# A change to a kernel

A Trainium2 kernel in raw Bass. Each change is traced through the code before it is run; then its result is given, and at the end why.

## The inputs

From the reference program:

~~~python
D_MODEL = 1024
BATCH = 1
SEQ = 256
DEPTH = 2
N_A_LAYERS = DEPTH // 2
N_B_LAYERS = DEPTH - N_A_LAYERS
HEAD_DIM = 64
RWKV_HEADS = D_MODEL // HEAD_DIM
DECAY_LORA = 64
AAA_LORA = 64
GATE_LORA = 160
ATTN_HEADS = D_MODEL // HEAD_DIM
KV_HEADS = 4
GROUP = ATTN_HEADS // KV_HEADS
WINDOW = 128
BLOCK = 128
D_FF = 2816
CONV_WIDTH = 3
RMS_EPS = 1e-6
GN_EPS = 64e-5
NEG_INF = -1e30
N_MIXERS = 2
CHUNK = 128
GMLP_WIDTH = 2 * D_MODEL
GMLP_GROUPS = 8
GMLP_GROUP_DIM = GMLP_WIDTH // GMLP_GROUPS
FOX_HEAD_DIM = 64
FOX_HEADS = D_MODEL // FOX_HEAD_DIM
FOX_WIDTH = FOX_HEADS * FOX_HEAD_DIM
Q_BLOCK = 128
D_FF_2 = 4 * D_MODEL
N_GMLP = (DEPTH + 1) // 2
N_FOX = DEPTH // 2
LN_EPS = 1e-5
_drawn_inputs = setup_inputs
def setup_inputs(seed=0):
    out = dict(first_inputs(seed))
    for name, value in second_inputs(seed + 1).items():
        if name != "x":
            out[name + "_2"] = value
    return out
def setup_inputs(seed=0):
    import zlib
    import numpy as np
    out = dict(_drawn_inputs(seed))
    spreads = {}
    factors = {'w_decay1': 8.0,
     'w_decay2': 8.0,
     'sinks': 5.565,
     'conv_b': 3.408,
     'gmlp_ln_g_2': 8.0,
     'gmlp_ln_b_2': 8.0,
     'fox_q_g_2': 30.947,
     'fox_k_g_2': 33.54,
     'mix_norm_g_2': 5.824,
     'mlp_norm_g_2': 3.805}
    for name, (base, spread) in spreads.items():
        noise = np.random.default_rng([zlib.crc32(name.encode()), seed]).standard_normal(out[name].shape)
        drawn = base * np.exp(spread * noise) if base else spread * noise
        out[name] = __import__('jax').numpy.asarray(drawn.astype(out[name].dtype))
    for name, factor in factors.items():
        out[name] = (out[name] * factor).astype(out[name].dtype)
    return out
~~~

## The kernel

This version passes the check below. Parts that the changes do not touch are left out, as marked.

~~~python
from contextlib import ExitStack
import concourse.bass as bass
from concourse import mybir
ACT = mybir.ActivationFunctionType
ALU = mybir.AluOpType
F32 = mybir.dt.float32
F32R = mybir.dt.float32r
AXX = mybir.AxisListType.X
P = 128
T = 256
NT = T // P
D = 1024
# ... lines 13 to 18 left out
NPG = 2048 // 256
# ... lines 20 to 35 left out
def weight_stream(A):
# ... lines 37 to 73 left out
    phase("gu", [u(gin, 256 * p) for p in range(NPG)])
    phase("gd", [d(A["gmlp_w_out_2"][0], 256 * p) for p in range(NPG)])
# ... lines 76 to 97 left out
def build(nc, A, out):
# ... lines 99 to 105 left out
    with ExitStack() as ctx:
# ... lines 107 to 710 left out
        def _(pe):
# ... lines 712 to 1121 left out
            for g in range(NPG):
# ... lines 1123 to 1125 left out
            mu_, md, HP0 = unit0(at["gu"]), unit0(at["gd"]), 2 * NP1
            vg = S(G_V, 4096).rearrange("p (n c) -> p n c", c=2048)
            wst = S(G_W, 1024).rearrange("p (g t) -> p g t", t=P)
            def gate_up(p):
# ... lines 1130 to 1133 left out
                for j in range(2):
                    u_unit(pe, mu_ + 2 * p + j, bank(4 + p % 4, T, T * j), xn_hi, xn_lo)
# ... lines 1136 to 1146 left out
            def gate_down(q):
                pe.wait_ge(hlo_done, HP0 + q + 1)
                if q == 0:
                    pe.wait_ge(act_done, HP0 + NPG)
                h, l = hid(xm_hi, q % 3), hid(xm_lo, q % 3)
                if q == NPG - 1:
                    d_last_pair(pe, md + 2 * q, h, l, 4)
                    return
                for j in range(2):
                    d_unit(pe, md + 2 * q + j, h[:, j, :], l[:, j, :], q == 0 and j == 0, False, base=4)
            for p in range(NPG - 1):
# ... lines 1158 to 1160 left out
            gate_up(NPG - 1)
            spatial(2)
            spatial(3)
            for q in range(NPG):
                gate_down(q)
                if q + 4 < NPG:
                    spatial(q + 4)
            def mlp(l, split):
                m0, HP0 = unit0(at[f"mlp{l}"]), 2 * NP1 + NPG + l * NP2
# ... lines 1170 to 1247 left out
        def _(act):
            nxt = [0]
            def upto(m):
                while nxt[0] < m:
                    split_hi(act, nxt[0])
                    nxt[0] += 1
# ... lines 1254 to 1503 left out
                    whole(2, i)
                for q, ends in FFN_TAIL:
                    taps(q)
                    split_all(split_hi, act, m0, ends[0])
                    gelu(q)
                    if q == NP1 - 1:
                        warm(ACT.Sqrt)
                    split_all(split_hi, act, m0, ends[1])
                    hid_hi(q)
                    nxt[0] = split_all(split_hi, act, m0, ends[2])
            conv_ffn(0)
            boundary(2, unit0(at["kvd"]), 1)
            split_x(2, 3, V_KVG, xm_hi)
            split_x(3, 3, V_NORM + 32, xn_hi)
            m = unit0(at["kvd"])
            upto(m + 6)
            act.wait_ge(unit_done, m + 4)
            kdup = S(W_KD, 1024).rearrange("p (n g r c) -> p n g r c", g=4, r=2, c=HD)
            for tok in range(NT):
                k_tok = bank(4 + tok, 256).rearrange("p (g c) -> p g c", c=HD)
                A_(kdup[:, tok, :, :, :], k_tok.unsqueeze(2).to_broadcast([P, 4, 2, HD]), ACT.Copy)\
                    .then_inc(kdup_done, 1)
                A_(S(W_V + 256 * tok, 256), bank(4 + tok, 256, 256), ACT.Copy).then_inc(v_done, 1)
                act.sem_inc(proj_done, 1)
                proj_q[0] += 1
            def swa_keys():
                for b in range(2):
                    act.wait_ge(kt_ps, b + 1)
                    kz = S(W_KZ).rearrange("p (g u t) -> p g u t", u=2, t=T)
                    A_(kz[0:64, 2 * b:2 * b + 2, 0, :], f3(bank(b))[0:64], ACT.Copy).then_inc(kz_done, 1)
            proj("q", f3(S(W_Q)), scale=SCALE, between=swa_keys)
            warm(ACT.Exp)
            def attention(a, name, fox):
                N0, m0 = 16 * a, unit0(at[name])
                st = S(AT_ST, 160).rearrange("p (h k) -> p h k", k=10)
                def half_hi(s):
                    for b in range(2):
                        act.wait_ge(att_ot, 4 * a + 2 * s + b + 1)
                        f = 4 * s + 2 * b
                        A_(xn_hi[:, f:f + 2, :], f3(bank(2 * s + b)), ACT.Copy).then_inc(att_ohi, 1)
                for h in range(H):
                    act.wait_ge(att_nm, N0 + h + 1)
                    pt = att_P(h)
                    if not fox:
                        A_(st[:, h, 8:10], st[:, h, 2:4], ACT.Exp, bias=S(AT_SINK, H)[:, h:h + 1])
                    A_(pt[:, 0:128], pt[:, 0:128], ACT.Exp, bias=st[:, h, 2:3], scale=-1.0,
                       accum_out=st[:, h, 4:5])
                    A_(pt[:, 128:384], pt[:, 128:384], ACT.Exp, bias=st[:, h, 3:4], scale=-1.0,
                       accum_out=st[:, h, 5:6]).then_inc(att_exp, 1)
                    if h == 2:
                        upto(m0 + 3)
                half_hi(0)
                upto(m0 + 4)
                half_hi(1)
                warm(ACT.Sqrt)
                ends(name)
            attention(0, "ao", False)
            boundary(3, unit0(at["ffn1"]), 2, 4)
            split_x(4, 4, V_NORM + 48)
            warm(ACT.Gelu_apprx_tanh)
            conv_ffn(1)
            boundary(4, unit0(at["gv"]), 3)
            split_x(5, 5, V_MIX)
            warm(ACT.Gelu_apprx_tanh)
            m = unit0(at["gv"])
            vg = S(G_V, 4096).rearrange("p (n c) -> p n c", c=2048)
            for h in range(2):
                upto(m + 8 * h + 11)
                act.wait_ge(unit_done, m + 8 * h + 8)
                for tok in range(NT):
                    A_(vg[:, tok, 1024 * h:1024 * h + 1024], acc(tok, base=4 - 4 * h), ACT.Gelu_apprx_tanh,
                       accum_out=stat[:, 16 + 2 * tok + h:17 + 2 * tok + h]).then_inc(gv_done, 1)
            mu_, md, HP0 = unit0(at["gu"]), unit0(at["gd"]), 2 * NP1
            upto(mu_ + 4)
            act.wait_ge(gvar_done, 1)
            for tok in range(NT):
                A_(S((C_A, G_U + 2048)[tok], 2048), vg[:, tok, :], ACT.Square, bias=stat[:, 20 + tok:21 + tok],
                   accum_out=stat[:, 22 + tok:23 + tok]).then_inc(gsq_done, 1)
                upto(mu_ + 5 + tok)
            act.wait_ge(gsq_done, 2)
# ... lines 1584 to 1590 stand in the diff
                gate_act(q)
            warm(ACT.Sqrt)
            def gate_hi(q):
                act.wait_ge(prod_done, HP0 + q + 1)
                if q >= 3:
                    act.wait_ge(unit_done, md + 2 * q - 4)
                A_(hid(xm_hi, q % 3), S(C_H, 512).rearrange("p (f t) -> p f t", t=T), ACT.Copy).then_inc(hhi_done, 1)
            gate_hi(0)
            gate_act(NPG - 1)
            gate_hi(1)
            for q in range(NPG):
                upto(md + min(2 * q + 5, 2 * NPG + 1))
                if q + 2 < NPG:
                    gate_hi(q + 2)
            def mlp(l):
                m0, HP0 = unit0(at[f"mlp{l}"]), 2 * NP1 + NPG + l * NP2
                def relu(q, i=None):
                    m = m0 + 2 if q == 0 else m0 + 4 * q - (2 if q == NP2 - 1 else 0)
                    act.wait_ge(unit_done, (0 if i is None else 12 * i) + m)
                    if q >= 1 or i is not None:
                        act.wait_ge(prod_done, (0 if i is None else 3 * i) + HP0 + q)
                    A_(S(C_A, 512), bank(4 + q % 3), ACT.Relu).then_inc(act_done, 1)
                def hid_hi(q, i=None):
                    act.wait_ge(prod_done, (0 if i is None else 3 * i) + HP0 + q + 1)
                    if q >= 3 or i is not None:
                        act.wait_ge(unit_done, (0 if i is None else 12 * i) + m0 + 4 * q - 6)
                    A_(hid(xm_hi, q % 3), S(C_H, 512).rearrange("p (f t) -> p f t", t=T), ACT.Copy)\
                        .then_inc(hhi_done, 1)
                def whole(p, i=None):
                    u0 = m0 + 2 + 4 * (p - 1)
                    relu(p - 1, i)
                    hid_hi(p - 1, i)
                    for k in range(3, 7):
                        split_hi(act, u0 + k, i)
                upto(m0 + 5)
                with act.Fori(0, 4) as i:
                    for p in (1, 2, 3):
                        whole(p, i)
                for q, units in MLP_TAIL:
                    relu(q)
                    hid_hi(q)
                    nxt[0] = split_all(split_hi, act, m0, units)
            boundary(5, unit0(at["mlp0"]))
            split_x(6, 6, V_MLP)
            mlp(0)
            boundary(6, unit0(at["fk"]))
            split_x(7, 7, V_MIX + 8)
            mk, mq, mg, mv, mo = (unit0(at[n]) for n in ("fk", "fq", "fg", "fv", "fo"))
            def head_squares(m, base):
                act.wait_ge(unit_done, m + 8)
                for tok in range(NT):
                    A_(S(F_V + D * tok, D), acc(tok, base=base), ACT.Square).then_inc(fsq_done, 1)
            def head_rms(which):
                act.wait_ge(fss_done, 2 * which + 2)
                o = 64 * which
                A_(sm[:, o + 32:o + 64], sm[:, o:o + 32], ACT.Sqrt, bias=epsc[:, 0:1], scale=1.0 / HD)\
                    .then_inc(frms_done, 1)
            def head_half(which, b0, dst, g):
                for b in range(4):
                    act.wait_ge(ft_ps, 4 * which + b + 1)
                    A_(fox_z(dst)[0:64, 2 * b:2 * b + 2, 0, :], f3(bank(b0 + b))[0:64], ACT.Copy, scale=g[0:64, :])\
                        .then_inc(fz_done, 1)
            upto(mk + 8)
            act.wait_ge(flog_ps, 1)
            z, t1 = S(F_T2, T)[0:H, :], S(F_T1, T)[0:H, :]
            bf = S(F_BF, 1)[0:H, :]
            A_(z, bank(0, T)[0:H, :], ACT.Identity, bias=bf)
            A_(t1, bank(0, T)[0:H, :], ACT.Abs, bias=bf).then_inc(flog_ev, 1)
            upto(mq + 2)
            head_squares(mk, 4)
            upto(mq + 4)
            head_rms(0)
            upto(mq + 8)
            act.wait_ge(kz_built, 2)
            head_half(0, 4, F_KZ, col(V_FK))
            upto(mg + 2)
            act.wait_ge(fss_done, 2)
            head_squares(mq, 0)
            upto(mg + 4)
            head_rms(1)
            act.wait_ge(flog_ev, 1)
            step(A_(t1, t1, ACT.Exp, scale=-1.0))
            A_(t1, t1, ACT.Ln, bias=1.0).then_inc(flog_act, 1)
            upto(mg + 8)
            head_half(1, 0, F_QZ, fqs)
            upto(mv + 2)
            act.wait_ge(unit_done, mg + 8)
            for tok in range(NT):
                A_(S(F_G + D * tok, D), acc(tok, base=4), ACT.Sigmoid).then_inc(fgate_done, 1)
            warm(ACT.Exp)
            upto(mo + 2)
            act.wait_ge(unit_done, mv + 8)
# ... lines 1683 to 1689 left out
        def _(dve):
            nxt = [0]
            def upto(m):
                while nxt[0] < m:
                    split_lo(dve, nxt[0])
                    nxt[0] += 1
# ... lines 1696 to 2189 left out
            mu_, md, HP0 = unit0(at["gu"]), unit0(at["gd"]), 2 * NP1
            vg = S(G_V, 4096).rearrange("p (n c) -> p n c", c=2048)
            for tok in range(NT):
                upto(mu_ + 4 + tok)
# ... lines 2194 to 2198 left out
            for tok in range(NT):
                upto(mu_ + 6 + tok)
# ... lines 2201 to 2203 left out
            upto(md + 1)
# ... lines 2205 to 2214 left out
            upto(md + 3)
            gate(1)
            for q in range(NPG):
                upto(md + min(2 * q + 5, 2 * NPG + 1))
                if q + 2 < NPG:
                    gate(q + 2)
            add_out(5, unit0(at["mlp0"]), 4)
            def mlp(l):
                m0, HP0 = unit0(at[f"mlp{l}"]), 2 * NP1 + NPG + l * NP2
# ... lines 2224 to 2323 left out
~~~

## The check

Each version is built for the chip and then run in the instruction-level simulator with its race detector on. The run must end, and the outputs must be finite and agree with the reference within bounds. A version can fail by a data race, a semaphore race, a deadlock, NaN or inf, wrong values, a read of memory that it has not written, or a refusal by the build. The simulator fills memory that was never written with NaN and refuses most reads of bytes that still belong to an earlier tile. The race detector takes semaphore waits and drains, with what follows from them, as order. Queue order serves between TensorE's matmuls and transposes, except in the row-tile case below; on another engine it does not order a compute instruction's write after an earlier compute instruction's read, whatever the distance. It also counts as data races, when nothing orders them, two engines on one PSUM bank and 32-partition quadrant, reads included; two matmuls from different row tiles of one tiling mode into one bank and quadrant; and two Pool instructions in which different Q7 cores both read or both write the same 16 partitions, the cores being counted from each operand's start partition. A wait on an engine's compute instruction covers its earlier compute instructions. Most reads of SBUF or PSUM bytes last written under another tensor's name are refused, padding included.

## Change 1, to the kernel above

~~~diff
--- before.py
+++ after.py
@@ -1584,7 +1584,7 @@
             A_(stat[:, 24:26], stat[:, 22:24], ACT.Sqrt, bias=epsc[:, 2:3], scale=1.0 / 2048).then_inc(gstd_done, 1)
             warm(ACT.Gelu_apprx_tanh)
             def gate_act(q):
-                upto(mu_ + 2 * q + 5)
+                upto(mu_ + 2 * q + (5 if q < NPG - 1 else 4))
                 act.wait_ge(unit_done, mu_ + 2 * q + 2)
                 A_(S(G_U + 512 * q, 512), bank(4 + q % 4), ACT.Gelu_apprx_tanh).then_inc(act_done, 1)
             for q in range(NPG - 1):
~~~

### Trace

1. The diff has one hunk, in the ScalarE program's `gate_act(q)`. The argument of `upto` stays `mu_ + 2 * q + 5` for q below `NPG - 1` and becomes `mu_ + 2 * q + 4` for q = `NPG - 1`. It touches the schedule of `split_hi` on the weight units. No buffer, bank, operand or semaphore increment is added, removed or resized; one `split_hi` call moves later.

2. Numbers. `NPG = 2048 // 256` = 8. `gate_up(p)` consumes units `mu_ + 2 * p + j`, so phase "gu" holds 16 units, and `phase("gd", ...)` follows it directly. Hence md = mu_ + 16. The ScalarE `upto(m)` runs `split_hi` for every unit index below m, each once, in order.

3. The ScalarE trips. q = 0 gives `upto(mu_ + 5)`, q = 3 gives `upto(mu_ + 11)`, q = 6 gives `upto(mu_ + 17)` = `upto(md + 1)`, all as before. For q = 7 the old call was `upto(mu_ + 19)` = `upto(md + 3)`; the new one is `upto(mu_ + 18)` = `upto(md + 2)`. Unit md + 2 is therefore no longer split at this point. The next call is `upto(md + min(2 * q + 5, 2 * NPG + 1))` at q = 0, which is `upto(md + 5)` and splits units md + 2, md + 3 and md + 4.

4. Is any unit lost? The last trip gives min(19, 17) = 17, so `upto(md + 17)` as before. `nxt` catches up at q = 0, so the set of units and their order on ScalarE are unchanged. No unit goes unsplit in program text.

5. Does `gate_act(7)` itself still get what it waits for? It has `act.wait_ge(unit_done, mu_ + 2 * q + 2)`, that is mu_ + 16. TensorE needs gate units mu_ + 14 and mu_ + 15 for `gate_up(NPG - 1)`; both were split by `upto(md + 1)` at q = 6. That wait does not depend on unit md + 2, so the late split does not block it.

6. What stands between `gate_act(NPG - 1)` and the late split? The lines are `gate_act(NPG - 1)`, `gate_hi(1)`, then the loop with `upto(md + 5)`. `gate_hi(1)` begins with `act.wait_ge(prod_done, HP0 + q + 1)`, that is HP0 + 2. So unit md + 2 gets its `split_hi` only after `prod_done` reaches HP0 + 2.

7. Who brings `prod_done` to HP0 + 2? The second gate product is `gate(1)` on VectorE, whose body is left out. Its place is printed: `upto(md + 3)` and then `gate(1)`. VectorE's `upto` runs `split_lo(dve, nxt[0])`, so before `gate(1)` it must finish issuing `split_lo` for unit md + 2. VectorE's preceding call is `upto(md + 1)`, so units md + 1 and md + 2 are split in this very call.

8. Does `split_lo` of a unit need `split_hi` of the same unit? Both bodies are left out. The names, and the paired `xn_hi`, `xn_lo` operands, show a value split into a rounded high part and its remainder, and a remainder cannot be formed before the high part exists. The two schedules support this: ScalarE stands at md + 1 before `gate_hi(0)`, with VectorE `upto(md + 1)` before the first gate; at q = 0 both use md + 5 before gate 2. The old md + 3 matched VectorE's `upto(md + 3)` exactly.

9. The cycle. ScalarE waits in `gate_hi(1)` for `prod_done` >= HP0 + 2. VectorE, in `upto(md + 3)`, waits in `split_lo` for the high half of unit md + 2. That half comes from `split_hi` in ScalarE's `upto(md + 5)`, behind the blocked wait. The Trainium skill, in its overview of the architecture, gives each engine its own instruction stream, joined to others only by semaphores; a wait placed ahead in that stream holds the split behind it. The skill's PSUM page also calls the ScalarE and VectorE queues strict FIFO.

10. Can TensorE break the cycle? `gate_down(0)` waits on `hlo_done` HP0 + 1 and `act_done` HP0 + 8; it may run with units md and md + 1. Its completion raises `unit_done`, but supplies neither the high half of unit md + 2 nor the second product. `gate_down(1)` needs that unit and the second hidden pair, so it stops as well.

11. Other hazards of the move: the split at `upto(md + 5)` would write the same places later, in the same order, so no new overlap arises ahead of the stall.

12. Forecast: the cycle of step 9 is met on every schedule, provided `split_lo` waits for its own unit's `split_hi`, the only unseen link. The run should stop with ScalarE, VectorE and then TensorE waiting for ever.

Verdict before the run: it deadlocks (chance of passing: 4 in 100).

### Result

The version deadlocked.

~~~text
DeadlockException: Deadlock detected!
simulate(): machine quiescent with 7 timeline(s) still parked — deadlock:
  Core 0: DVE waits for ACT, ACT waits for DVE.
  The program has branches, so an instruction said to be still to come may never run.
  Core 0: DVE is stuck at I-12811 (TensorTensor, kernel.py:401): hi_done (Sem106) is 218 and must be >= 219. ACT I-10483 (Activation, kernel.py:394) would add 1, but comes 2 instructions after I-10480, where ACT is stuck; 109 more instructions would add to it.
  Core 0: ACT is stuck at I-10480 (Activation, kernel.py:1597): prod_done (Sem184) is 23 and must be >= 24. DVE I-12817 (TensorTensor, kernel.py:2212) would add 1, but comes 3 instructions after I-12811, where DVE is stuck; 20 more instructions would add to it.
  Core 0: PE is stuck at I-6399 (EventSemaphore, just before kernel.py:411): hlo_done (Sem186) is 23 and must be >= 24. DVE I-12819 (TensorTensor, kernel.py:2085) would add 1, but comes 4 instructions after I-12811, where DVE is stuck; 20 more instructions would add to it.
  Core 0: SP is stuck at I-342 (DMACopy, kernel.py:534): lo_done (Sem107) is 218 and must be >= 220. DVE I-12811 (TensorTensor, kernel.py:401) would add 1, but DVE is stuck at it; 109 more instructions would add to it.
  Core 0: PL is stuck at I-680 (DMACopy, kernel.py:684): tr_done (Sem129) is 24 and must be >= 28. PE I-6609 (Matmult, kernel.py:724) would add 1, but comes 192 instructions after I-6399, where PE is stuck; 11 more instructions would add to it.
~~~

## Trying a fix

Step 9 found this cycle. DVE, stuck at `hi_done` 218, needs 219 from ACT I-10483; ACT, stuck at `prod_done` 23, needs 24, which is HP0 + 2, from DVE I-12817. A repair in ScalarE's program must split unit md + 2 after `gate_act(NPG - 1)` but before `gate_hi(1)`.

~~~diff
--- before.py
+++ after.py
@@ -1598,4 +1598,5 @@
             gate_hi(0)
             gate_act(NPG - 1)
+            upto(md + 3)
             gate_hi(1)
             for q in range(NPG):
~~~

The added `upto(md + 3)` issues the missing `split_hi` before ScalarE waits for the second product, so VectorE can finish its own `upto(md + 3)` and run `gate(1)`. The split still follows the last gate activation, as the change intended. That activation needs only units through mu_ + 15, already split. Order and counts of splits stay equal. The remaining risk is a wait in a left-out body that relied on the earlier place, which seems small. Chance of passing: 95 in 100.

The patched version passed the check.

The pass confirms that a split of unit md + 2 between `gate_act(NPG - 1)` and `gate_hi(1)` breaks the cycle and that the left-out bodies accept that place; the patched version was not run on a chip. The patch cures the fault. The split stays behind the last gate activation and gives up only its further delay past `gate_hi(1)`. The later `upto(md + 5)` still precedes `gate_hi(2)` and needs no mending. The text before the diff says that a repair must put the split after `gate_act(NPG - 1)`; that is too strict. In ScalarE's program the cycle asks only that the split stand before `gate_hi(1)`, as the old place inside `gate_act` did; the place behind the activation serves to keep what the change set out to do.

## Why change 1 failed

A split that another engine waits for before its next product has to stand, in the stream of the engine that issues it, ahead of any wait there for that product. The rule is in the code's waits and in the skill's account of one instruction stream per engine, with strict FIFO for ScalarE and VectorE. Before the change, the old `upto` inside the last `gate_act` supplied the split first. A chip would hang at the same waits (not run).

The trace in hindsight. Step 7 with step 9 decided it, and both hold. Step 8 rested on left-out bodies, inferring from names that `split_lo` waits for its own unit's `split_hi`; the message's `hi_done` wait bears it out. Step 12 was wrong to call this the only unseen link: that `gate(1)` raises `prod_done`, which step 7 uses, also lay in a left-out body, and the message shows it at kernel.py:2212. Step 10 is confirmed too, by TensorE's stop at `hlo_done`. Step 11 also leaned on unseen `split_hi` lines. The patched version shows that the split may follow the last gate activation; the place that step 11 speaks of, behind `gate_hi(1)`, stays untested.

To carry over. When work that another engine waits for is moved later in its own engine's stream, as the high half of a split is here, find the other engine's wait for it, and look for a wait between the old and new places that can be met only after the other engine has passed that point.
